# A change to a kernel

A Trainium2 kernel in raw Bass. Each change is traced through the code before it is run; then its result is given, and at the end why.

## The inputs

From the reference program:

~~~python
D_MODEL = 1024
BATCH = 1
SEQ = 256
DEPTH = 2
N_META = 16
GRID_W = 64
GLA_HEADS = 4
GLA_DK = 64
GLA_DV = 128
GLA_KEY = GLA_HEADS * GLA_DK
GLA_VAL = GLA_HEADS * GLA_DV
GLA_RANK = 16
GLA_TAU = 16.0
CHUNK = 64
ATT_HEADS = 8
ATT_KV_HEADS = 2
HEAD_DIM = 64
ATT_Q = ATT_HEADS * HEAD_DIM
ATT_KV = ATT_KV_HEADS * HEAD_DIM
Q_BLOCK = 128
ROPE_THETA = 10000.0
D_FF = 2816
EPS = 1e-6
IN_SIZES = (GLA_KEY, GLA_KEY, GLA_VAL, GLA_VAL, GLA_RANK, GLA_RANK,
            ATT_Q, ATT_KV, ATT_KV, D_MODEL, D_MODEL)
D_IN = sum(IN_SIZES)
SPLIT_POINTS = tuple(int(s) for s in np.cumsum(IN_SIZES)[:-1])
N_MIXERS = 2
N_CONV_LAYERS = (DEPTH + N_MIXERS - 1) // N_MIXERS
N_ATTN_LAYERS = DEPTH // N_MIXERS
CONV_WIDTH = 3
N_HEADS = 16
KV_LATENT = 128
N_IDX_HEADS = 8
IDX_DIM = 64
TOPK_MAX = 256
ATTN_IN_WIDTH = N_HEADS * KV_LATENT + KV_LATENT + N_IDX_HEADS * IDX_DIM + IDX_DIM + N_IDX_HEADS
N_BUCKETS = 32
MAX_DISTANCE = 128
N_GROUPS = 8
EXPERTS_PER_GROUP = 8
LN_EPS = 1e-5
def setup_inputs(seed=0):
    out = dict(first_inputs(seed))
    for name, value in second_inputs(seed + 1).items():
        if name != "x":
            out[name + "_2"] = value
    return out
def setup_inputs(seed=0):
    import zlib
    import numpy as np
    out = dict(_drawn_inputs(seed))
    spreads = {}
    factors = {'gla_gn': 3.408,
     'q_norm': 8.0,
     'k_norm': 8.0,
     'b_merge': 7.234,
     'kv_norm_g_2': 8.0,
     'kidx_ln_g_2': 6.977,
     'kidx_ln_b_2': 8.0,
     'router_bg_2': 8.0,
     'router_be_2': 8.0}
    for name, (base, spread) in spreads.items():
        noise = np.random.default_rng([zlib.crc32(name.encode()), seed]).standard_normal(out[name].shape)
        drawn = base * np.exp(spread * noise) if base else spread * noise
        out[name] = __import__('jax').numpy.asarray(drawn.astype(out[name].dtype))
    for name, factor in factors.items():
        out[name] = (out[name] * factor).astype(out[name].dtype)
    return out
~~~

## The kernel

This version passes the check below. Parts that the changes do not touch are left out, as marked.

~~~python
from contextlib import ExitStack
import numpy as np
import concourse.bass as bass
from concourse import mybir
ALU = mybir.AluOpType
ACT = mybir.ActivationFunctionType
AX = mybir.AxisListType
F32 = mybir.dt.float32
F32R = mybir.dt.float32r
I32 = mybir.dt.int32
P = 128
D = 1024
KD = D // P
SEQ, META = 256, 16
T = SEQ + META
TILES = [(0, 128), (128, 128), (256, 16)]
FF = 2816
NF = FF // P
# ... lines 19 to 22 left out
NH2 = 16
# ... lines 24 to 27 left out
NE = 64
SLOTS = 32
MORE = 16
NBLK = NE + MORE
GROUP = 4
NG0, NG = NE // GROUP, NBLK // GROUP
RING = 3
SLOT = 4096
HIGHS, CHUNK = 3, 1408
class Layout:
    def __init__(self):
        self.at, self.n = {}, 0
    def add(self, name, n):
        self.at[name] = (self.n, n)
        self.n += n
    def __call__(self, buf, name, rows=P):
        a, n = self.at[name]
# ... lines 45 to 55 stand in the diff
    s = Layout()
    for name, n in (("gains", 48), ("final", 8), ("gla_b", 8), ("gla_gn", 8), ("qn", 2), ("kn", 2),
                    ("bmerge", 32), ("convk", 24), ("kvg", 1), ("kig", 1), ("kib", 1), ("rb", 144),
                    ("ln1g", 16), ("ln1b", 16), ("ln2g", 16), ("ln2b", 16), ("rel", NH2), ("gla_w", 512)):
        s.add(name, n)
    return s
def constants():
# ... lines 63 to 69 left out
    put("ident", np.eye(P))
    put("ones", np.ones((P, P)))
    put("mean_d", np.full((P, P), 1.0 / D))
    put("mean128", np.full((P, P), 1.0 / 128))
    put("mean64", (p[:, None] // 64 == p[None] // 64) / 64.0)
# ... lines 75 to 80 left out
    put("swap", sw)
    put("before", p[:, None] < p[None])
    put("sum4", (p[:, None] % 32) == np.arange(32)[None])
    put("low", (p[:, None] % 64) <= np.arange(64)[None])
    put("high", (p[:, None] % 64) >= np.arange(64)[None])
# ... lines 86 to 115 left out
    put("blocks", np.tile(np.arange(MORE), (P, 1)))
    put("first", np.tile(SLOTS * np.arange(NE), (P, 1)))
    put("late", np.tile(SLOTS * (NE - 1 - np.arange(NE)), (P, 1)))
    put("groups", np.tile(GROUP * np.arange(MORE // GROUP), (P, 1)))
# ... lines 120 to 122 left out
        self.w13, self.w2, self.sel, self.g_full, self.xg, self.up, self.hs, self.t = w13, w2, sel, g_full, xg, up, hs, t
        self.sg, self.ht, self.y, self.ys, self.put, self.added, self.ps, self.ss = sg, ht, y, ys, put, added, ps, ss
class Steps:
    def __init__(self, eng, own):
        self.eng, self.own, self.sent, self.seen, self.last = eng, own, {}, {}, None
    def done(self, ins, sem=None):
        sem = sem or self.own
        self.sent[sem] = self.sent.get(sem, 0) + 1
        ins.then_inc(sem, 1)
        self.last = (sem, self.sent[sem])
    def settle(self):
        self.eng.wait_ge(*self.last)
    def need(self, sem, k=1):
        self.seen[sem] = self.seen.get(sem, 0) + k
        self.eng.wait_ge(sem, self.seen[sem])
def weight_plan(w):
    plan = []
    def rows(src, a=None, b=None):
# ... lines 141 to 152 left out
    def ffn(l, j):
        for g in range(NF // 2):
            def up(buf, g=g):
# ... lines 156 to 159 left out
        for c in range(4):
            for h in range(2):
                def down(buf, c=c, h=h):
# ... lines 163 to 201 left out
def chunk_plan(plan):
    chunks = []
    def add(label, view, k, cols):
        chunks.append((label, k, cols, view))
    for label, _ in plan:
        kind = label[0]
        if kind == "up":
            for ft in range(2):
                for m in range(2):
                    add(label, lambda buf, m=m, ft=ft: buf[:, 0:SLOT].rearrange(
                        "p (m k n) -> p m k n", m=2, k=KD)[:, m, :, ft * P:(ft + 1) * P], KD, P)
        elif kind == "down":
            for dt in range(2):
                add(label, lambda buf, dt=dt: buf[:, 0:11 * 256].rearrange(
                    "p (k n) -> p k n", k=11)[:, :, dt * P:(dt + 1) * P], 11, P)
        elif kind == "conv":
            for q in (1, 2, 0):
                add(label, lambda buf, q=q: buf[:, 0:KD * 384].rearrange(
                    "p (k n) -> p k n", k=KD)[:, :, q * P:(q + 1) * P], KD, P)
        elif kind == "pa":
            for kk in range(4):
                for x in (label, ("pb", label[1])):
                    add(x, lambda buf, kk=kk: buf[:, 0:SLOT].rearrange(
                        "p (k n) -> p k n", k=4)[:, :, kk * 2 * P:(kk + 1) * 2 * P], 4, 2 * P)
        elif kind in ("out", "convout", "d_q"):
            for m in range(4):
                add(label, lambda buf, m=m: buf[:, 0:SLOT].rearrange(
                    "p (k n) -> p k n", k=KD)[:, :, m * P:(m + 1) * P], KD, P)
        elif kind == "d_out":
            for m in range(2):
                for h in range(2):
                    add(label, lambda buf, m=m, h=h: buf[:, 0:SLOT].rearrange(
                        "p (k n) -> p k n", k=NH2)[:, KD * h:KD * h + KD, m * P:(m + 1) * P], KD, P)
# ... lines 235 to 240 stand in the diff
        twins = {}
        def sb(name, shape, dt=F32, twin=False):
# ... lines 243 to 246 left out
        def rounded(view):
            return bass.AP(tensor=twins[view.tensor.name], offset=view.offset, ap=view.ap)
        def part(view):
            return rounded(view).bitcast(F32)
        def sem(name):
            return ctx.enter_context(nc.semaphore(name))
        CST, SM = sb("CST", [P, CL.n]), sb("SM", [P, SL.n])
        H = sb("H", [P, KD, T])
# ... lines 255 to 258 left out
        IDS = sb("IDS", [1, MORE + 1], I32)
        RING_B = [sb(f"wring{i}", [P, SLOT], twin=True) for i in range(RING)]
        RING_B.append(sb("wring3", [P, HIGHS * CHUNK], twin=True))
        ARENA = sb("ARENA", [P, ARENA_N], twin=True)
        bank = [ctx.enter_context(nc.psum_tensor(f"bank{i}", [P, 512], F32)) for i in range(8)]
        X2, R2 = H[:, :, 0:SEQ], XN[:, :, 0:SEQ]
        def const(name, rows=P):
            return CL(CST, name, rows)
        def small(name, rows=P):
            return SL(SM, name, rows)
        class Arena:
            def __init__(self, start=0):
                self.n = start
            def __call__(self, *shape):
                n = int(np.prod(shape))
                v = ARENA[:, self.n:self.n + n]
                self.n += n
                assert self.n <= ARENA_N, self.n
                names = "abcd"[:len(shape)]
                kw = {names[i]: shape[i] for i in range(1, len(shape))}
                return v.rearrange(f"p ({' '.join(names)}) -> p {' '.join(names)}", **kw) if kw else v
        bank_full = {e: [sem(f"bank{b}_full_{e}") for b in range(8)] for e in ("act", "dve")}
        bank_free = {e: [sem(f"bank{b}_free_{e}") for b in range(8)] for e in ("act", "dve")}
        act_step, dve_step = sem("act_step"), sem("dve_step")
        w_ready = [sem(f"w_ready{i}") for i in range(RING)]
        half_used = sem("half_sum_done")
        wh_ready, wl_ready = sem("weights_high_ready"), sem("weights_low_ready")
# ... lines 286 to 292 stand in the diff
        x_tile = sem("x_tile")
        sq_ready = sem("sq_ready")
        std_ready = sem("std_ready")
        xn_ready = sem("xn_ready")
        silu_ready = sem("silu_ready")
        hid_ready = sem("hid_ready")
        a2d, a2p = sem("act_result_for_dve"), sem("act_result_for_pe")
        d2a, d2p = sem("dve_result_for_act"), sem("dve_result_for_pe")
        rows_done = sem("products_from_other_rows_done")
        pv_done = sem("values_product_done")
        gla_ready = sem("decayed_keys_ready")
        tbl_row, tbl_w, tbl_r = sem("bias_row_ready"), sem("bias_table_written"), sem("bias_table_read")
        ids_ready = sem("ids_ready")
        M = []
        for l in range(2):
            M.append(MoeSignals(
                w13=[sem(f"moe{l}_w13_ready{i}") for i in range(GROUP)],
                w2=[sem(f"moe{l}_w2_ready{i}") for i in range(GROUP)],
                **{k: sem(f"moe{l}_{name}") for k, name in (
                    ("sel", "select_ready"), ("g_full", "gather_full"), ("xg", "gathered"), ("up", "up_full"),
# ... lines 313 to 315 left out
        stored = sem("stored")
        plan = weight_plan(w)
        where, count, owner, n = {}, [0] * RING, [None] * RING, 0
        for label, view in plan:
            if view is None:
                where[label] = (0, 0, owner + [before_it])
# ... lines 322 to 326 left out
            where[label] = (s, count[s], owner[s])
            owner[s] = before_it = label
        chunks = chunk_plan(plan)
        def chunk_views(c):
            label, k, n, view = chunks[c]
            at = c % HIGHS * CHUNK
            high = RING_B[RING][:, at:at + k * n].rearrange("p (k n) -> p k n", k=k)
            return view(RING_B[where[label][0]]), high
        chunk_use = {}
        last_use = {}
# ... lines 337 to 343 stand in the diff
        PR, PT, ST1 = a(3, T), a(2, 3, 128), a(8, 4)
        GT, BC, EL = a(4, T), a(4, T), a(4, T)
        QB, XR = Arena(a.n)(6, T), Arena(a.n + 6 * T)(6, T)
# ... lines 347 to 352 left out
        a = Arena()
        CV_C, CV_U, CV_T, CV_V, CV_H = a(2, SEQ), a(2, SEQ + 2), a(2, SEQ), a(KD, SEQ), a(KD, SEQ)
        a = Arena()
        CK, CKN, CKT, KX, KN2, WI = a(SEQ), a(SEQ), a(2, P), a(SEQ), a(SEQ), a(2, 8)
        QI, Q2, O2 = a(4, SEQ), a(NH2, SEQ), a(NH2, SEQ)
        MSK = a(2, SEQ)
        SC, WK = Arena(a.n)(2, SEQ), Arena(a.n + 2 * SEQ)(2, SEQ)
        O2H = a(NH2, SEQ)
        BIAS0, BIAS1 = a(NH2, P), a(NH2, SEQ)
        RL, LG2, PR2, PT2, M8, ST2 = a(2, SEQ), a(2, SEQ), a(3, SEQ), a(2, 2, P), a(8), a(8, 4)
        a = Arena()
# ... lines 364 to 366 left out
        DG, ROWS, GS, PC, SLC, CMB = a(8, P), a(4, SEQ), a(2, P), a(GROUP), a(4), a(MORE)
# ... lines 368 to 383 left out
        def _(pe):
# ... lines 385 to 389 left out
            def products(b, reader, freer, groups):
                claim(b)
                for g in groups:
                    if g is None:
                        st.done(ins, rows_done)
                        st.settle()
                        continue
                    for i, (o, l, r) in enumerate(g):
                        ins = nc.tensor.matmul(o, l, r, start=(i == 0), stop=(i == len(g) - 1))
                st.done(ins, bank_full[reader][b])
                if freer:
                    held[b] = freer
# ... lines 402 to 405 left out
                    ins = nc.tensor.transpose(o, i, const("ident", n)[:, 0:n])
# ... lines 407 to 416 left out
            def split_sum(o, tiles, start=True, stop=True, before=None, cols=slice(0, P), again=False):
# ... lines 418 to 420 left out
                low, high = chunk_views(c)
# ... lines 422 to 439 left out
            def cols_of(label, n):
                return slot(label)[:, 0:KD * n].rearrange("p (k n) -> p k n", k=KD)
            def rows(x, n=T):
                return [x[:, k, 0:n] for k in range(KD)]
            def pairs(high, low, n, m=T):
                return [(high[:, k, 0:m], low[:, k, 0:m]) for k in range(n)]
            def column_means(b, wgt, tiles, reader):
                claim(b)
                for k, x in enumerate(tiles):
                    st.need(sq_ready)
                    ins = nc.tensor.matmul(bank[b][:, 0:x.shape[1]], const(wgt), x, start=(k == 0),
                                           stop=(k == len(tiles) - 1))
                st.done(ins, bank_full[reader][b])
            def rms_norm():
                column_means(7, "mean_d", rows(SQ), "act")
            def layer_norm(b):
                claim(b)
                for k in range(KD):
                    st.need(sum_tile)
                    ins = nc.tensor.matmul(bank[b][:, 0:SEQ], const("mean_d"), R2[:, k, :], start=(k == 0),
# ... lines 460 to 462 left out
                column_means(b + 1, "mean_d", rows(SQ, SEQ), "act")
                st.need(x_tile, KD)
            def ffn(l, j):
                rms_norm()
                tiles = pairs(SQ, XN, KD)
                for f in range(NF):
# ... lines 469 to 471 left out
                    for m, e in ((0, "act"), (1, "dve")):
                        claim(pair + m)
# ... lines 474 to 479 stand in the diff
                        for dt in range(2):
# ... lines 481 to 484 left out
                            ins = split_sum(bank[b][:, 0:T], tiles[h * 11:h * 11 + 11], start=(h == 0), stop=(h == 1),
                                            before=last_hidden if (c, h, dt) == (0, 1, 0) else None)
# ... lines 487 to 491 left out
            def gate_tile(l, g):
                v = cols_of(("gate", l, g // 4), 512)
                b, m = 6 + g % 2, g % 4
                products(b, "act", "act",
# ... lines 496 to 498 left out
            def mixer(l):
# ... lines 500 to 502 left out
                products(0, "dve", "dve",
                         [[(bank[0][32 * d:32 * d + 16, 0:T], v[:, k, 16 * d:16 * d + 16], x)
                           for k, x in enumerate(rows(XN))] for d in range(2)])
                for kv in range(2):
                    products(1 + kv, "act", "dve",
                             [[(bank[1 + kv][64 * half:64 * half + 64, 0:T], v[:, k, 32 + 64 * kv:96 + 64 * kv], x)
                               for k, x in enumerate(rows(XN))] for half in range(2)])
                products(3, "act", "act",
# ... lines 511 to 654 left out
                for h in range(4):
                    b = (0, 1, 6, 7)[h]
                    st.need(sq_ready)
                    products(b, "act", None, [[(bank[b][:, 0:T], const("mean128"), SQ[:, h, :])]])
                st.need(d2p)
# ... lines 660 to 667 left out
                            held[b] = "dve"
                st.need(d2p)
# ... lines 670 to 679 stand in the diff
                    for q, e in ((1, "act"), (2, "dve"), (0, "dve")):
                        split_products(3 * (k % 2) + q, e, pairs(SQ, XN, KD, SEQ))
                st.need(d2p, KD)
# ... lines 683 to 685 left out
            def attention():
                v = cols_of(("d_idx",), 200)
                xs = rows(X2, SEQ)
                products(0, "dve", "dve", [[(bank[0][:, 0:SEQ], v[:, k, 0:P], x) for k, x in enumerate(xs)]])
                products(1, "dve", "dve",
                         [[(bank[1][64 * half:64 * half + 64, 0:SEQ], v[:, k, P:P + 64], x)
                           for k, x in enumerate(xs)] for half in range(2)])
                products(2, "dve", "dve",
# ... lines 694 to 697 left out
                for m in range(4):
                    products(3 + m, "act", "act",
                             [[(bank[3 + m][:, 0:SEQ], v[:, k, m * P:(m + 1) * P], x) for k, x in enumerate(xs)]])
                used(("d_qi",))
                st.need(d2p)
                products(7, "dve", "dve", [[(bank[7][:, 0:SEQ], const("mean64"), KX)]])
                st.need(a2p)
                products(0, "act", None, [[(bank[0][:, 0:SEQ], const("mean128"), LG2[:, 0, :])]])
                st.need(a2p)
                products(1, "act", None, [[(bank[1][:, 0:SEQ], const("mean64"), LG2[:, 1, :])]])
                st.need(d2p)
# ... lines 709 to 712 left out
                st.need(d2p)
# ... lines 714 to 767 left out
            def experts(l):
# ... lines 769 to 804 left out
                def down(b, u, i):
# ... lines 806 to 824 left out
                def group(i):
                    peeled = isinstance(i, int)
                    gather(i)
                    for u in range(GROUP):
# ... lines 829 to 836 left out
                        ins.then_inc(m.up, 1)
                        if not (peeled and u == 0):
                            down(b - 1, (u - 1) % GROUP, i if u else i - 1)
                        pe.wait_ge(m.hs, b + 1)
                        atleast(pe, m.ht, b)
                        for f in range(4):
                            ins = nc.tensor.matmul(TURN[:, f * 32:f * 32 + 32], HS[:, f * P:(f + 1) * P], const("sum4"),
# ... lines 844 to 849 left out
                down(GROUP * n - 1, GROUP - 1, n - 1)
# ... lines 851 to 858 left out
                for b in range(4):
                    claim(b)
# ... lines 861 to 868 stand in the diff
                ffn(l, 1)
            rms_norm()
# ... lines 871 to 879 left out
        def _(act):
            st = Steps(act, act_step)
            A = nc.scalar.activation
            def mark(s):
                st.settle()
                st.done(act.nop(), s)
            def copy(out, b, view, s=None):
                st.need(bank_full["act"][b])
                st.done(A(out, view, ACT.Copy), s or bank_free["act"][b])
            progress = {"chunk": 0}
            def high_part():
# ... lines 891 to 896 left out
                w_, high = chunk_views(c)
                st.done(A(rounded(high), w_, ACT.Copy), wh_ready)
            def square(k, first=False):
                if not first:
                    st.need(h_tile)
                st.done(A(SQ[:, k, :], H[:, k, :], ACT.Square), sq_ready)
# ... lines 903 to 906 left out
            def deviation(out, b, eps, n, s):
                st.need(bank_full["act"][b])
                st.done(A(out, bank[b][:, 0:n], ACT.Sqrt, bias=const(eps)), s)
            def rms_norm(first=False):
# ... lines 911 to 916 stand in the diff
                for k in range(KD):
                    st.done(A(SQ[:, k, 0:SEQ], R2[:, k, :], ACT.Square), sq_ready)
                deviation(RS[:, 0:SEQ], b + 1, "eps_ln", SEQ, std_ready)
            def ffn(first=False, dense_next=False):
                rms_norm(first)
                split_input(XN)
                if first:
                    for _ in range(HIGHS):
                        high_part()
                for f in range(NF):
                    pair = 2 * (f % 2)
                    if f >= 2:
                        st.need(hid_ready)
                    st.need(bank_full["act"][pair])
# ... lines 931 to 936 stand in the diff
                        high_part()
                    if j >= 3 and (j - 1) % 4 >= 2:
                        square((j - 1) // 4 * 2 + (j - 1) % 4 - 2)
                square(KD - 1)
            def gate_tile(l, g):
                b, at = 6 + g % 2, l * 16 + g
                st.need(bank_full["act"][b])
                st.done(A((GA, GB)[g // 8][:, g % 8, :], bank[b][:, 0:T], ACT.Sigmoid,
                          bias=small("bmerge")[:, at:at + 1]), bank_free["act"][b])
# ... lines 946 to 951 stand in the diff
                    st.done(A(S2[:, i, :], bank[b][:, 0:T], ACT.Square), a2d)
                st.need(bank_full["act"][3])
# ... lines 954 to 958 left out
                for m in range(4):
                    copy(QK[:, m, :], m, bank[m][:, 0:T])
                for i in range(6):
                    deviation(S2[:, i, :], i, "eps_rms", T, a2d)
                for t, (a_, nt) in enumerate(TILES):
                    b = (6, 7, 6)[t]
                    copy(VA[0:nt, t, :], b, bank[b][0:nt, :])
# ... lines 966 to 970 left out
                st.done(A(EL, EL, ACT.Ln, bias=const("one")[:, 0:1]), a2d)
# ... lines 972 to 984 left out
                for n in range(len(units) + 2):
# ... lines 986 to 991 left out
                    if n >= 2 and units[n - 2][1] == 2 and units[n - 2][0] % 2 == 1:
# ... lines 993 to 997 left out
                        mark(o_made)
# ... lines 999 to 1005 left out
                for h in range(4):
                    deviation(SQ[:, 4 + h, :], (0, 1, 6, 7)[h], "eps_rms", T, a2d)
                for i in range(16):
                    high_part()
# ... lines 1010 to 1019 stand in the diff
                    b = 3 * (k % 2) + 1
                    st.need(bank_full["act"][b])
# ... lines 1022 to 1024 left out
                    mark(a2d)
# ... lines 1026 to 1030 left out
            def attention():
# ... lines 1032 to 1035 left out
                for m in range(4):
                    copy(QI[:, m, :], 3 + m, bank[3 + m][:, 0:SEQ])
                st.need(d2a)
                st.done(A(LG2[:, 1, :], KX, ACT.Square), a2p)
                deviation(LG2[:, 0, :], 0, "eps_rms", SEQ, a2d)
                deviation(LG2[:, 1, :], 1, "eps_ln", SEQ, a2d)
                copy(CKT, 2, bank[2][:, 0:SEQ].rearrange("p (a b) -> p a b", a=2))
                for _ in range(HIGHS):
                    high_part()
                for m in range(8):
                    copy(Q2[:, m, :], 3 + m % 4, bank[3 + m % 4][:, 0:SEQ])
# ... lines 1047 to 1051 left out
                for m in range(8, 16):
                    copy(Q2[:, m, :], 3 + m % 4, bank[3 + m % 4][:, 0:SEQ])
                    high_part()
                units = [(h, t) for h in range(NH2) for t in range(2)]
                for n in range(len(units) + 3):
# ... lines 1057 to 1066 left out
                    if n >= 3 and units[n - 3][1] == 1:
# ... lines 1068 to 1072 left out
                        mark(o_made)
                for _ in range(13):
                    high_part()
            def experts(l):
                for q in range(4):
                    copy(XTOK[:, q // 2, (q % 2) * 512:(q % 2) * 512 + 512], 4 + q, bank[4 + q][:, :])
# ... lines 1079 to 1081 left out
                for q, b in ((0, 3), (1, 0)):
                    copy(ROWS[:, 2 * q:2 * q + 2, :], b, bank[b][:, :].rearrange("p (a b) -> p a b", a=2))
                mark(a2d)
# ... lines 1085 to 1090 left out
                def group(i):
                    peeled = isinstance(i, int)
                    for u in range(GROUP):
                        b = GROUP * i + u
                        act.wait_ge(m.up, b + 1)
# ... lines 1096 to 1101 left out
                        A(SGM[:, :], TURN[:, 0:64], ACT.Silu).then_inc(m.sg, 1)
                group(0)
# ... lines 1104 to 1111 stand in the diff
                ffn(dense_next=True)
            rms_norm()
# ... lines 1114 to 1122 left out
        def _(dve):
            st = Steps(dve, dve_step)
            v = nc.vector
            TT, TS, STT = v.tensor_tensor, v.tensor_scalar, v.scalar_tensor_tensor
            def mark(s):
                st.settle()
                st.done(dve.nop(), s)
# ... lines 1130 to 1132 left out
            def bcast(x, n):
                return x.unsqueeze(1).to_broadcast([x.shape[0], n, x.shape[1]])
            def inner(x, n):
                return x.unsqueeze(2).to_broadcast([x.shape[0], x.shape[1], n])
            def normed_and_split(gain, at, out, s, n=T):
                st.need(std_ready)
                then(v.reciprocal(RS[:, 0:n], RS[:, 0:n]))
                for k in range(KD + 1):
                    if k < KD:
                        st.done(STT(out[:, k, 0:n], H[:, k, 0:n], small(gain)[:, at + k:at + k + 1], RS[:, 0:n],
# ... lines 1143 to 1147 left out
            def normed(gain, at, out, s, n=T):
                st.need(std_ready)
                then(v.reciprocal(RS[:, 0:n], RS[:, 0:n]))
                for k in range(KD):
                    st.done(STT(out[:, k, 0:n], H[:, k, 0:n], small(gain)[:, at + k:at + k + 1], RS[:, 0:n],
                                ALU.mult, ALU.mult), s)
            def layer_norm(b, gain, bias, i):
                st.need(bank_full["dve"][b])
                st.done(TT(R2, R2, bcast(bank[b][:, 0:SEQ], KD), ALU.subtract), d2a)
                mark(bank_free["dve"][b])
# ... lines 1158 to 1160 left out
                for k in range(KD):
                    at = i * KD + k
                    st.done(TS(X2[:, k, :], R2[:, k, :], small(gain)[:, at:at + 1], small(bias)[:, at:at + 1],
                               ALU.mult, ALU.add), x_tile)
            def sum_from(b, k):
                st.need(bank_full["dve"][b])
                st.done(STT(R2[:, k, :], X2[:, k, :], ALPHA, bank[b][:, 0:SEQ], ALU.mult, ALU.add), sum_tile)
                mark(bank_free["dve"][b])
            def ffn(l, j):
                normed_and_split("gains", (l * 3 + 2 * j) * KD, XN, xn_ready)
                for f in range(NF):
# ... lines 1172 to 1177 left out
                for c in range(4):
                    for dt in range(2):
                        b, k = (4 if c % 2 == 0 else 0) + dt, 2 * c + dt
                        st.need(bank_full["dve"][b])
                        st.done(STT(H[:, k, :], bank[b][:, 0:T], 0.5, H[:, k, :], ALU.mult, ALU.add), h_tile)
                        mark(bank_free["dve"][b])
# ... lines 1184 to 1189 stand in the diff
                st.done(v.tensor_copy(LR[32:48, :], bank[0][32:48, 0:T]), bank_free["dve"][0])
                for i, b in ((4, 1), (5, 2), (0, 4), (1, 5), (2, 6), (3, 7)):
                    st.need(a2d)
                    st.done(v.tensor_copy(QB[:, i, :], bank[b][:, 0:T]), bank_free["dve"][b])
                for i in range(4):
                    st.need(bank_full["dve"][4 + i])
                    st.done(TS(GT[:, i, :], bank[4 + i][:, 0:T], small("gla_b")[:, l * 4 + i:l * 4 + i + 1], None,
                               ALU.add), bank_free["dve"][4 + i])
                st.settle()
                st.done(TS(BC, GT, 0.0, None, ALU.min), d2a)
                for i in range(6):
                    st.need(a2d)
                    then(v.reciprocal(S2[:, i, :], S2[:, i, :]))
                    g = small("qn" if i < 4 else "kn")[:, l:l + 1]
                    st.done(STT(XR[:, i, :], QB[:, i, :], g, S2[:, i, :], ALU.mult, ALU.mult), d2p)
                st.settle()
                for i in range(6):
                    cos, sin = (const("cosq"), const("sinq")) if i < 4 else (const("cos"), const("sin"))
# ... lines 1208 to 1210 left out
                    st.done(TT(QR[:, i, :], QR[:, i, :], QB[:, i, :], ALU.add), None if i < 5 else d2p)
                st.need(a2d)
                then(TT(GT, BC, EL, ALU.subtract))
                then(TS(GT, GT, 1.0 / 16.0, None, ALU.mult))
                for i in range(4):
                    st.done(v.tensor_tensor_scan(BC[:, i, :], const("restart"), GT[:, i, :], 0.0, ALU.mult, ALU.add))
# ... lines 1217 to 1219 left out
                for i in range(4):
                    total = BC[:, i, 63:256:64].unsqueeze(2).to_broadcast([P, 4, 64])
# ... lines 1222 to 1232 left out
                for n in range(len(units) + 2):
# ... lines 1234 to 1244 left out
                    if n >= 2:
# ... lines 1246 to 1248 left out
                        src = bank[b][:, 0:256].rearrange("p (a b) -> p a b", a=2)
# ... lines 1250 to 1264 left out
                for s in range(4):
                    for d in range(2):
# ... lines 1267 to 1269 left out
                        src = bank[b][:, q * 256:q * 256 + 256]
                        free = bank_free["dve"][b] if q == 1 else None
                        if s == 0:
                            st.done(v.tensor_copy(ST[:, d, 0, :], src))
                        else:
                            c = s - 1 if d == 0 else 3 - s
                            for tile in range(2):
                                cs = slice(tile * P, tile * P + P)
                                st.done(STT(ST[:, d, s, cs], ST[:, d, s - 1, cs], DEC[:, 2 * d + tile, c:c + 1],
                                            src[:, cs], ALU.mult, ALU.add), free if tile else None)
                    st.settle()
                for h in range(4):
                    st.need(a2d)
                    then(v.reciprocal(SQ[:, 4 + h, :], SQ[:, 4 + h, :]))
                    g = small("gla_gn")[:, l * 4 + h:l * 4 + h + 1]
# ... lines 1285 to 1288 left out
                    st.done(TT(rounded(AT[:, h, :]), AT[:, h, :], part(ATH[:, h, :]), ALU.subtract),
                            None if h < 3 else d2p)
                for k in range(KD):
# ... lines 1292 to 1298 left out
                    st.done(TT(rounded(GA[:, k, :]), GA[:, k, :], part(GAH[:, k, :]), ALU.subtract),
                            None if k < KD - 1 else d2p)
                for k in range(KD):
                    b = 4 + k % 4
# ... lines 1303 to 1312 stand in the diff
                    u, o, t0 = CV_U[:, k % 2, :], CV_V[:, k, :], CV_T[:, k % 2, :]
                    b = 3 * (k % 2)
                    w_ = [small("convk")[:, j * KD + k:j * KD + k + 1] for j in range(3)]
# ... lines 1316 to 1319 left out
                    mark(d2a)
                    then(TS(t0, u[:, 0:SEQ], w_[0], None, ALU.mult))
# ... lines 1322 to 1326 left out
                    st.done(TT(rounded(o), o, part(CV_H[:, k, :]), ALU.subtract), d2p)
                for k in range(KD):
                    sum_from(6 + k % 2, k)
            def attention():
                mark(x_made)
                st.need(bank_full["dve"][0])
                st.done(v.tensor_copy(CK, bank[0][:, 0:SEQ]), d2a)
                mark(bank_free["dve"][0])
                st.need(bank_full["dve"][1])
                st.done(v.tensor_copy(KX, bank[1][:, 0:SEQ]), d2p)
                mark(bank_free["dve"][1])
                st.need(bank_full["dve"][2])
                st.done(TS(WI, bank[2][:, 0:16].rearrange("p (a b) -> p a b", a=2), 8.0 ** -0.5, None, ALU.mult),
# ... lines 1340 to 1342 left out
                mark(bank_free["dve"][7])
# ... lines 1344 to 1358 left out
                for t in range(2):
                    ns = P * (t + 1)
                    sc, wk = SC[:, t, 0:ns], WK[:, t, 0:ns]
                    for r in range(TOPK // 8):
                        src = sc if r == 0 else wk
# ... lines 1364 to 1369 left out
                dve.wait_ge(tbl_r, 16 * 8)
# ... lines 1371 to 1402 left out
            def experts(l):
# ... lines 1404 to 1441 left out
                then(v.tensor_tensor_scan(CNT[:, 1, :], const("one"), CNT[:, 0, :], 0.0, ALU.mult, ALU.add))
# ... lines 1443 to 1472 left out
                def select(i, done_before):
                    atleast(dve, m.ss, done_before)
                    atleast(dve, m.g_full, 2 * i)
                    for t in range(2):
                        TS(GS[:, t, :], const("iota"), SLC[:, t:t + 1], None, ALU.is_equal).then_inc(m.ss, 1)
                    dve.wait_ge(m.ss, done_before + 2)
                    for t in range(2):
                        ins = STT(GS[:, t, :], const("iota"), SLC[:, 2 + t:3 + t], GS[:, t, :], ALU.is_equal, ALU.add)
                    ins.then_inc(m.sel, 1)
                    dve.wait_ge(m.sel, i + 1)
                    TS(SLC, SLC, float(-GROUP * SLOTS), None, ALU.add).then_inc(m.ss, 1)
                select(0, 0)
                def group(i):
                    for half in range(2):
                        dve.wait_ge(m.g_full, 2 * i + half + 1)
                        if half == 0:
                            atleast(dve, m.up, GROUP * i)
# ... lines 1490 to 1505 left out
                    TS(PC, PC, float(GROUP * SLOTS), None, ALU.add).then_inc(m.ss, 1)
                group(0)
# ... lines 1508 to 1515 stand in the diff
                ffn(l, 1)
            normed_and_split("final", 0, H, x_tile, SEQ)
# ... lines 1518 to 1525 left out
            layer_norm(0, "ln2g", "ln2b", 1)
# ... lines 1527 to 1537 stand in the diff
                    low, high = chunk_views(c)
                    pool.wait_ge(wh_ready, c + 1)
                    st.done(nc.gpsimd.tensor_tensor(rounded(low), low, part(high), ALU.subtract), wl_ready)
            n_q, n_out = (len([c for c in chunks if c[0][0] == kind]) for kind in ("d_q", "d_out"))
            at = len(chunks) - n_q - n_out
            def low_outputs(o, high, n):
                for h in range(n):
                    st.need(o_made)
                    st.done(nc.gpsimd.tensor_tensor(rounded(o[:, h, :]), o[:, h, :], part(high[:, h, :]),
                                                    ALU.subtract), xl_ready)
# ... lines 1548 to 1565 stand in the diff
            low_outputs(O2, O2H, NH2)
# ... lines 1567 to 1575 stand in the diff
                    sp.dma_start(v[:, :, j, :], w[name][l][bass.ds(e, 1)].rearrange("o (k p) n -> p (o k) n", p=P)
                                 ).then_inc(M[l].w13[u], 16)
            def load_w2(l, u, e):
                sp.dma_start(W2B[:, u, :].rearrange("p (k n) -> p k n", k=2),
                             w["exp_w2_2"][l][bass.ds(e, 1)].rearrange("o (k p) n -> p (o k) n", p=P)
                             ).then_inc(M[l].w2[u], 16)
            def expert_weights(l, i, own):
                for u in range(GROUP):
                    b = GROUP * i + u
                    e = b if own else sp.value_load(IDS[0:1, bass.ds(b - NE, 1)], min_val=0, max_val=NE - 1)
                    sp.wait_ge(M[l].up, b - GROUP + 1)
                    load_w13(l, u, e)
                    sp.wait_ge(M[l].y, b - GROUP + 1)
                    load_w2(l, u, e)
            done_moe = 0
            for label, view in plan:
                s, _, before = where[label]
                if view is None:
                    l = label[1]
                    sp.dma_start(RW[:, :, 0:8], w["router_wg_2"][l].rearrange("(k p) n -> p k n", p=P)
                                 ).then_inc(rw_ready, 16)
                    sp.dma_start(RW[:, :, 8:72], w["router_we_2"][l].rearrange("(k p) n -> p k n", p=P)
                                 ).then_inc(rw_ready, 16)
                    first = before
                    for u in range(GROUP):
                        sp.wait_ge(*last_use[first[u]])
                        load_w13(l, u, u)
                    if l == 0:
                        sp.wait_ge(*last_use["down", 1, 1, 3, 1])
                    for u in range(GROUP):
                        load_w2(l, u, u)
                    with sp.Fori(1, NG0) as i:
                        expert_weights(l, i, own=True)
                    sp.wait_ge(ids_ready, l + 1)
                    n = NG0 + sp.value_load(IDS[0:1, MORE:MORE + 1], min_val=0, max_val=NG - NG0)
                    with sp.Fori(NG0, NG) as i:
                        with sp.If(i < n):
                            expert_weights(l, i, own=False)
                    sp.wait_ge(M[l].y, GROUP * n)
                    continue
                if before is not None:
# ... lines 1617 to 1622 stand in the diff
BIG_INPUTS = ["ffn_w_gate", "ffn_w_up", "ffn_w_down", "w_in", "w_pa", "w_pb", "w_out", "conv_w_in_2", "conv_w_out_2",
              "attn_w_in_2", "attn_w_out_2", "router_wg_2", "router_we_2", "exp_w1_2", "exp_w3_2", "exp_w2_2"]
def pack_smalls(x):
# ... lines 1626 to 1649 left out
    put("rel", x["rel_bias_2"])
# ... lines 1651 to 1655 left out
def kernel(**inputs):
# ... lines 1657 to 1660 left out
    h0 = np.concatenate([x["x"][0], x["meta_tokens"]], axis=0).T.reshape(KD, P, T).transpose(1, 0, 2)
    arrays = {"cst": constants(), "smalls": pack_smalls(x), "h0": np.ascontiguousarray(h0)}
# ... lines 1663 to 1669 stand in the diff
    got = np.asarray(r.results[0]["out"])
    return np.ascontiguousarray(got.transpose(2, 1, 0).reshape(1, SEQ, D))
~~~

## The check

Each version is built for the chip and then run in the instruction-level simulator with its race detector on. The run must end, and the outputs must be finite and agree with the reference within bounds. A version can fail by a data race, a semaphore race, a deadlock, NaN or inf, wrong values, a read of memory that it has not written, or a refusal by the build. The simulator fills memory that was never written with NaN and refuses most reads of bytes that still belong to an earlier tile.

## Change 1, to the kernel above

~~~diff
--- before.py
+++ after.py
@@ -45,11 +45,11 @@
         return buf[0:rows, a:a + n]
 def const_layout():
     c = Layout()
-    for name, n in (("ident", 128), ("ones", 128), ("mean_d", 128), ("mean128", 128), ("mean64", 128),
-                    ("swap", 128), ("before", 128), ("sum4", 32), ("low", 64), ("high", 64),
+    for name, n in (("mean_d", 128), ("eps_rms", 1), ("eps_ln", 1), ("ident", 128), ("ones", 128), ("mean128", 128),
+                    ("mean64", 128), ("swap", 128), ("before", 128), ("sum4", 32), ("low", 64), ("high", 64),
                     ("cos", T), ("sin", T), ("cosq", T), ("sinq", T), ("restart", T),
                     ("causal", 512), ("future", 512), ("onehot", 384), ("rev8", 8), ("steps8", 8), ("iota", 128),
-                    ("row32", 1), ("eps_rms", 1), ("eps_ln", 1), ("one", 64), ("blocks", MORE), ("first", NE), ("late", NE), ("groups", 4)):
+                    ("row32", 1), ("one", 64), ("blocks", MORE), ("first", NE), ("late", NE), ("groups", 4)):
         c.add(name, n)
     return c
 def small_layout():
@@ -235,6 +235,8 @@
     return chunks
 GATE_STEPS = [n for n in range(24) if n % 3 != 2]
 ARENA_N = 24200
+CST_FIRST = 130
+ROW = 384
 def build_model(nc, w, cst_dram, small_dram, h0_dram, table_dram, out_dram):
     CL, SL = const_layout(), small_layout()
     with ExitStack() as ctx:
@@ -286,7 +288,8 @@
         x_made, xh_ready, xl_ready = sem("split_input_ready"), sem("input_high_ready"), sem("input_low_ready")
         xa_ready, o_made = sem("attention_input_high_ready"), sem("head_output_ready")
         x_at = {}
-        loaded = sem("loaded")
+        h_loaded, norm_loaded, small_loaded = sem("h_loaded"), sem("norm_constants_loaded"), sem("smalls_loaded")
+        cst_loaded = sem("constants_loaded")
         rw_ready = sem("router_weights_ready")
         h_tile = sem("h_tile")
         sum_tile = sem("sum_tile")
@@ -337,7 +340,7 @@
         a = Arena()
         HID, SG = a(NF, T), a(2, T)
         HIDH = Arena(a.n)(NF, T)
-        BROW, BBUF = a(NH2, 384), a(NH2, 384)
+        BROW = a(ROW)
         a = Arena()
         QK, VA, RA, LR, VB = a(4, T), a(3, 512), a(4, T), a(T), a(3, 128)
         QR, GA, GB, BT, AT = a(6, T), a(KD, T), a(KD, T), a(4, T), a(4, T)
@@ -474,6 +477,8 @@
                         ins = split_sum(bank[pair + m][:, 0:T], tiles,
                                         before=(lambda k: st.need(xn_ready)) if f == 0 and m == 0 else None)
                         chunk_done(ins, bank_full[e][pair + m])
+                if (l, j) == (0, 0):
+                    bias_rows()
                 tiles = pairs(HIDH, HID, NF)
                 for c in range(4):
                     for h in range(2):
@@ -670,10 +675,8 @@
                 for k in range(KD):
                     split_products(4 + k % 4, "dve", pairs(GAH, GA, KD))
             def bias_rows():
-                for h in range(NH2):
-                    st.need(d2p)
-                    products(h % 2, "act", "act",
-                             [[(bank[h % 2][:, 0:384], const("ones", 32), BROW[0:32, h, :])]])
+                pe.wait_ge(cst_loaded, 16)
+                products(6, "act", "act", [[(bank[6][0:NH2, 0:ROW], small("rel", 32), const("onehot", 32))]])
             def convolution():
                 st.need(x_tile, KD)
                 for k in range(KD):
@@ -861,8 +864,7 @@
                 for k in range(KD):
                     turns(4 + k % 4, "dve", "dve",
                           [(bank[4 + k % 4][:, t * P:(t + 1) * P], YT[:, t, k * P:(k + 1) * P]) for t in range(2)])
-            pe.wait_ge(loaded, 48)
-            bias_rows()
+            pe.wait_ge(norm_loaded, 16)
             for l in range(2):
                 ffn(l, 0)
                 mixer(l)
@@ -911,6 +913,7 @@
                 if first:
                     for k in range(KD):
                         square(k, True)
+                    act.wait_ge(norm_loaded, 16)
                 deviation(RS[:, :], 7, "eps_rms", T, std_ready)
             def layer_norm(b):
                 st.need(d2a)
@@ -931,6 +934,9 @@
                     st.done(A(SG[:, f % 2, :], bank[pair][:, 0:T], ACT.Silu), silu_ready)
                     high_part()
                     high_part()
+                if first:
+                    copy(BROW[0:NH2, :], 6, bank[6][0:NH2, 0:ROW])
+                    mark(tbl_row)
                 st.need(hid_ready, 2)
                 for j in range(16):
                     if j < 13 or dense_next:
@@ -946,6 +952,8 @@
             def mixer(l):
                 rms_norm()
                 if l == 0:
+                    act.wait_ge(cst_loaded, 16)
+                    act.wait_ge(small_loaded, 16)
                     act.wait_ge(tbl_w, 16)
                 for i, b in ((4, 1), (5, 2)):
                     st.need(bank_full["act"][b])
@@ -1010,10 +1018,6 @@
                     if i > KD:
                         square(i - KD - 1)
                 square(KD - 1)
-            def bias_rows():
-                for h in range(NH2):
-                    copy(BBUF[:, h, :], h % 2, bank[h % 2][:, 0:384])
-                mark(tbl_row)
             def convolution():
                 split_input(H, SEQ)
                 for k in range(KD):
@@ -1104,8 +1108,7 @@
                 rows_out(GROUP * own_and_more(act, l, group) - 1)
                 for b in range(4):
                     copy(YT[:, b // 2, b % 2 * 512:b % 2 * 512 + 512], b, bank[b][:, :])
-            act.wait_ge(loaded, 48)
-            bias_rows()
+            act.wait_ge(h_loaded, 16)
             for l in range(2):
                 ffn(first=(l == 0))
                 mixer(l)
@@ -1184,6 +1187,7 @@
             def mixer(l):
                 normed("gains", (l * 3 + 1) * KD, XN, xn_ready)
                 if l == 0:
+                    dve.wait_ge(cst_loaded, 16)
                     dve.wait_ge(tbl_w, 16)
                 st.need(bank_full["dve"][0])
                 st.done(v.tensor_copy(LR[0:16, :], bank[0][0:16, 0:T]))
@@ -1303,10 +1307,6 @@
                     st.need(bank_full["dve"][b])
                     st.done(TT(H[:, k, :], bank[b][:, 0:T], H[:, k, :], ALU.add), h_tile)
                     mark(bank_free["dve"][b])
-            def bias_rows():
-                for h in range(NH2):
-                    st.done(TS(BROW[0:32, h, :], const("onehot", 32), small("rel", 32)[:, h:h + 1], None, ALU.mult),
-                            d2p)
             def convolution():
                 st.done(v.memset(CV_U[:, :, 0:2], 0.0))
                 for k in range(KD):
@@ -1508,8 +1508,8 @@
                 own_and_more(dve, l, group)
                 for k in range(KD):
                     sum_from(4 + k % 4, k)
-            dve.wait_ge(loaded, 48)
-            bias_rows()
+            dve.wait_ge(h_loaded, 16)
+            dve.wait_ge(small_loaded, 16)
             for l in range(2):
                 ffn(l, 0)
                 mixer(l)
@@ -1527,11 +1527,6 @@
             x_at["end"] = st.sent[x_tile]
         @block.gpsimd
         def _(pool):
-            skew = P * 513
-            pool.wait_ge(tbl_row, 1)
-            pool.dma_start(table_dram[:, 0:skew].rearrange("h (p x) -> p h x", x=513)[:, :, 0:384], BBUF
-                           ).then_inc(tbl_w, 16)
-            pool.wait_ge(tbl_w, 16)
             st = Steps(pool, None)
             def low_parts(first, n):
                 for c in range(first, first + n):
@@ -1548,18 +1543,26 @@
             done = 0
             for l in range(2):
                 n_ffn = len([c for c in chunks if c[0][0] in ("up", "down") and c[0][1:3] == (l, 0)])
-                low_parts(done, n_ffn)
+                if l == 0:
+                    low_parts(0, 48)
+                    pool.wait_ge(tbl_row, 1)
+                    pool.dma_start(table_dram, BROW[0:NH2, :]).then_inc(tbl_w, 16)
+                    low_parts(48, n_ffn - 48)
+                else:
+                    low_parts(done, n_ffn)
                 low_outputs(BT, BTH, 4)
                 n_mixer = len([c for c in chunks if c[0][0] in ("pa", "pb", "out") and c[0][1] == l])
                 low_parts(done + n_ffn, n_mixer + n_ffn)
                 done += 2 * n_ffn + n_mixer
             low_parts(done, at - done)
+            pool.wait_ge(tbl_w, 16)
             pool.wait_ge(x_tile, x_at["attention"])
             for h in range(0, NH2, 4):
                 for t, dst in ((0, BIAS0), (1, BIAS1)):
                     n = P * (t + 1)
-                    src = table_dram[h:h + 4, 0:P * 512].rearrange("h (p x) -> p h x", x=512)
-                    pool.dma_start(dst[:, h:h + 4, :], src[:, :, 255 - P * t:255 - P * t + n]).then_inc(tbl_r, 16)
+                    src = bass.AP(tensor=table_dram.tensor, offset=h * ROW + 255 - P * t,
+                                  ap=[[-1, P], [ROW, 4], [1, n]])
+                    pool.dma_start(dst[:, h:h + 4, :], src).then_inc(tbl_r, 16)
             st.need(xa_ready)
             st.done(nc.gpsimd.tensor_tensor(rounded(R2), X2, part(SQ[:, :, 0:SEQ]), ALU.subtract), xl_ready)
             low_parts(at, n_q + HIGHS)
@@ -1567,9 +1570,9 @@
             low_parts(at + n_q + HIGHS, n_out - HIGHS)
         @block.sync
         def _(sp):
-            sp.dma_start(CST[:, :], cst_dram).then_inc(loaded, 16)
-            sp.dma_start(SM[:, :], small_dram).then_inc(loaded, 16)
-            sp.dma_start(H[:, :, :], h0_dram).then_inc(loaded, 16)
+            sp.dma_start(H[:, :, :], h0_dram).then_inc(h_loaded, 16)
+            sp.dma_start(CST[:, 0:CST_FIRST], cst_dram[:, 0:CST_FIRST]).then_inc(norm_loaded, 16)
+            sp.dma_start(SM[:, :], small_dram).then_inc(small_loaded, 16)
             def load_w13(l, u, e):
                 v = RING_B[u][:, 0:SLOT].rearrange("p (k m n) -> p k m n", k=KD, m=2)
                 for j, name in enumerate(("exp_w1_2", "exp_w3_2")):
@@ -1617,6 +1620,8 @@
                     sp.wait_ge(*last_use[before])
                 for dst, src in view(RING_B[s]):
                     sp.dma_start(dst, src).then_inc(w_ready[s], 16)
+                if label == ("up", 0, 0, 0):
+                    sp.dma_start(CST[:, CST_FIRST:CL.n], cst_dram[:, CST_FIRST:CL.n]).then_inc(cst_loaded, 16)
             sp.wait_ge(x_tile, x_at["end"])
             sp.dma_start(out_dram, X2).then_inc(stored, 16)
             sp.wait_ge(stored, 16)
@@ -1663,7 +1668,7 @@
     arrays.update({f"in_{n}": np.ascontiguousarray(x[n]) for n in BIG_INPUTS})
     drams = {n: nc.dram_tensor(n, a.shape, F32, kind="ExternalInput").ap() for n, a in arrays.items()}
     w = {n: drams[f"in_{n}"] for n in BIG_INPUTS}
-    table = nc.dram_tensor("bias_table", (NH2, P * 513), F32, kind="Internal").ap()
+    table = nc.dram_tensor("bias_table", (NH2, ROW), F32, kind="Internal").ap()
     out = nc.dram_tensor("out", (P, KD, SEQ), F32, kind="ExternalOutput").ap()
     build_model(nc, w, drams["cst"], drams["smalls"], drams["h0"], table, out)
     r = run_bass_kernel_spmd(nc, [arrays], core_ids=[0])
~~~

### Trace

1. The hunks in order.
- const_layout: mean_d, eps_rms and eps_ln move to the front of CST.
- New constants CST_FIRST = 130 and ROW = 384.
- Semaphore `loaded` is split into h_loaded, norm_loaded, small_loaded and cst_loaded.
- Arena: `BROW = a(ROW)` replaces two [16, 384] buffers.
- PE: `bias_rows()` is called inside ffn(0,0) after the up stage, as one product into bank 6. Its start waits norm_loaded.
- ACT: norm_loaded wait inside the first rms_norm, bank 6 copied to BROW before the down stage, mark(tbl_row), and new waits in mixer 0. Its old bias_rows is removed and its start waits h_loaded.
- DVE: cst_loaded wait in mixer 0, bias_rows removed, start waits h_loaded and small_loaded.
- Pool: the table write moves to after 48 low parts, and the table read becomes a hand-built pattern.
- SP: H is loaded first, CST in two pieces, the second after the first weight entry.
- The DRAM table becomes [16, 384].

2. Constant split. mean_d occupies 0..127, eps_rms 128, eps_ln 129, so 130 columns are in the first DMA. The first FFN uses `const("mean_d")` on PE (after norm_loaded) and `const("eps_rms")` on ACT (after norm_loaded, before `deviation`). Both lie inside 130. The late columns start at 130, and the two DMAs write disjoint bytes.

3. Who orders SM and H? DVE waits h_loaded and small_loaded before `normed_and_split` reads gains and H. ACT waits h_loaded before the squares. PE reads SQ after sq_ready. In bias_rows PE reads `small("rel", 32)` with only cst_loaded waited. Is SM landed? PE has already consumed xn_ready in the first up product, and DVE sends that after its small_loaded wait. The order is transitive. Each load semaphore receives exactly one DMA of 16, so no count is shared, which is what the Trainium skill's DMA page asks for.

4. Late constants. PE takes cst_loaded in bias_rows, ahead of every later ident, mean128 or sum4 use. ACT and DVE take it in mixer 0, and the ACT rms_norm ahead of that wait uses eps_rms only. Pool reads no CST in the printed lines. This closes.

5. The new product. lhsT is SM [32, 16], rhs is onehot [32, 384], out is bank 6 [16, 384], 1536 bytes and within one bank. Before: ones.T @ (onehot * rel[:, h]) per head. Now row h is the sum over r of rel[r, h] * onehot[r, x], the same number. Bank 6 is not used by the FFN stages: up uses 0..3, down uses 4, 5, 0, 1, and the norm uses 7. `products(6, "act", "act")` raises bank_full act 6, and ACT's `copy` waits it and raises bank_free act 6. The handshake holds.

6. Table addressing. Element address is h*384 + 255 - 128t - p + x. For t=0 it spans 255-127=128 to 255+127=382. For t=1 it spans 127-127=0 to 127+255=382. Both stay in the row of 384. Old skewed pitch: the address p*512+255-128t+x in rows of 513 is column 255-128t+x-p of row p; the same value. The read follows `pool.wait_ge(tbl_w, 16)`, so the DRAM write has landed.

7. Does the Pool placement deadlock? ACT makes 3 high parts, then 2 per f for 22 trips, 47 in all: chunks 0..46. Up takes 44 chunks, so 44, 45, 46 are down chunks. Pool's low_parts(0, 48) ends on chunk 47, whose wh_ready reaches 48 from the first j trip of the down loop. That trip comes after the BROW copy and tbl_row, and needs hid_ready and PE's progress, neither of which needs Pool beyond chunk 46. Pool then passes tbl_row. No cycle is visible.

8. BROW storage. The arena lines are:
`HID, SG = a(NF, T), a(2, T)`, `HIDH = Arena(a.n)(NF, T)`, `BROW = a(ROW)`.
HID takes 22*272 = 5984 columns, SG 544, so a.n = 6528. HIDH is allotted by a fresh Arena object, which leaves a.n at 6528, and covers 6528..12511. BROW therefore covers 6528..6911: all of HIDH tile 0 (272 columns) and 112 columns of tile 1, on partitions 0..15. Could the old code do this safely? There BROW (6528..12671) overlapped HIDH too, but it was filled and consumed before the first FFN, and the DMA source BBUF began at 12672, past HIDH.

9. Is HIDH live when ACT now writes BROW? PE sets `tiles = pairs(HIDH, HID, NF)` for the down stage and reads tiles 0..10 at h=0 of each c. The DVE lines that fill HIDH are left out, but hid_ready gates f >= 2 in ACT, and PE needs tiles 0 and 1 as down inputs. ACT writes `copy(BROW[0:NH2, :], 6, ...)` after the whole f loop. So live inputs of the down products are overwritten.

10. Does anything order PE's read and ACT's write? ACT's write waits bank_full act 6, raised by PE's bias product. PE then proceeds to chunk 44 (c=0, h=0, dt=0), reading HIDH tile 0. The only `before` hook, last_hidden, is at (0, 1, 0), later. The inputs of chunk 44 come from ACT's high part 44 and Pool's low part 44, both ahead of the BROW copy. PE has no printed wait on tbl_row, nor on bank_free act 6 before the mixer. The engines run independently, as the Trainium skill's overview states, and unsynchronised access to the same memory is a hazard. The pair is unordered.

11. Could the twin tensors separate the bytes? `rounded(view)` keeps the offset in the twin. Separate copies of ARENA (96,800 bytes per partition) and of the rings (49,152 + 16,896) would need about 325,000 bytes, above the 224 KiB the SBUF page gives. The twins share bytes, so the conflict is real.

12. Later trips. From chunk 47 on, the wh_ready chain orders PE after the copy, so for those down products (c=1 and on) the bytes hold bias values in place of HIDH on 16 partitions: a fault in any schedule. The race at chunks 44 to 46 comes first.

13. Weighing. Load splitting, the bias algebra, the skewed read and the Pool order all hold. The fault is ACT's BROW write over HIDH against PE's down reads. The race detector is expected to report it before any output is compared.

Verdict before the run: it fails with a data race (chance of passing: 4 in 100).

### Result

The version was refused by the build.

~~~text
ValueError: I-19386: neuron-cc cannot compile the DMA traced at kernel.py:1565. Its source access pattern on bias_table is [[-1, 128], [384, 4], [1, 128]] ([step, count] in elements, after Bass reshaped it to match the other side), starting at element 255. Dim 0 has a step of -1, and only a later dim may step backwards through DRAM. Issue one DMA for each step of dim 0, or copy in forward order and reorder afterwards (a matmul with a flipped identity reverses the partitions of finite values).
  line 1674, in kernel: r = run_bass_kernel_spmd(nc, [arrays], core_ids=[0])
~~~

## Trying a fix

The message refuses the first bias read (h=0, t=0): start 255, counts 128, 4, 128. The change's `ap=[[-1, P], [ROW, 4], [1, n]]` puts the step of -1 on the partitions, dim 0, where no backward step may stand; t=1 has the same step. Step 6 checked only addresses. A repair must give partition p its row shifted by p with forward steps. Writing each row 128 times at pitch 513 and reading at pitch 512 does that: p*512 + 255 - 128t + x is column 255 - 128t - p + x of copy p, within 0..382. One DMA can repeat the 16 rows of `BROW` with a step of 0. Steps 8 to 12 also found `BROW` at 6528 over `HIDH`, 6528..12511; it has to start at 12512.

~~~diff
--- before.py
+++ after.py
@@ -341,5 +341,5 @@
         HID, SG = a(NF, T), a(2, T)
         HIDH = Arena(a.n)(NF, T)
-        BROW = a(ROW)
+        BROW = Arena(a.n + NF * T)(ROW)
         a = Arena()
         QK, VA, RA, LR, VB = a(4, T), a(3, 512), a(4, T), a(T), a(3, 128)
@@ -1547,5 +1547,6 @@
                     low_parts(0, 48)
                     pool.wait_ge(tbl_row, 1)
-                    pool.dma_start(table_dram, BROW[0:NH2, :]).then_inc(tbl_w, 16)
+                    pool.dma_start(table_dram.rearrange("h (p x) -> h p x", x=513)[:, :, 0:ROW],
+                                   BROW[0:NH2, :].unsqueeze(1).to_broadcast([NH2, P, ROW])).then_inc(tbl_w, 16)
                     low_parts(48, n_ffn - 48)
                 else:
@@ -1561,7 +1562,6 @@
                 for t, dst in ((0, BIAS0), (1, BIAS1)):
                     n = P * (t + 1)
-                    src = bass.AP(tensor=table_dram.tensor, offset=h * ROW + 255 - P * t,
-                                  ap=[[-1, P], [ROW, 4], [1, n]])
-                    pool.dma_start(dst[:, h:h + 4, :], src).then_inc(tbl_r, 16)
+                    src = table_dram[h:h + 4, 0:P * 512].rearrange("h (p x) -> p h x", x=512)
+                    pool.dma_start(dst[:, h:h + 4, :], src[:, :, 255 - P * t:255 - P * t + n]).then_inc(tbl_r, 16)
             st.need(xa_ready)
             st.done(nc.gpsimd.tensor_tensor(rounded(R2), X2, part(SQ[:, :, 0:SEQ]), ALU.subtract), xl_ready)
@@ -1669,5 +1669,5 @@
     drams = {n: nc.dram_tensor(n, a.shape, F32, kind="ExternalInput").ap() for n, a in arrays.items()}
     w = {n: drams[f"in_{n}"] for n in BIG_INPUTS}
-    table = nc.dram_tensor("bias_table", (NH2, ROW), F32, kind="Internal").ap()
+    table = nc.dram_tensor("bias_table", (NH2, P * 513), F32, kind="Internal").ap()
     out = nc.dram_tensor("out", (P, KD, SEQ), F32, kind="ExternalOutput").ap()
     build_model(nc, w, drams["cst"], drams["smalls"], drams["h0"], table, out)
~~~

All eight reads regain the forward pattern that passed before, and every element they touch is written. The write still makes 16*128 = 2048 runs of 384 elements, as before. `BROW` ends at 12896, below 24200, and the `tbl_w` waits in mixer 0 keep it until the DMA has read it. The new risks are the step-0 source on the SBUF side and a fault in the split loads that a left-out line could hide; neither looks likely. Chance of passing: 82 in 100.

The patched version passed the check.

The pass confirms that the forward reads build and give the right values, and that the repeated `BROW` source is accepted; it was not run on a chip. The patch cures the fault for the check. It gives up the compact [16, 384] table, though not the single product. Moving `BROW` was never tested alone. "Step 6 checked only addresses" is false: it also checked values and `tbl_w`. Any free start past `HIDH` would serve `BROW`. The skewed table is not the only repair either: the message names one DMA for each step of dim 0, or a copy in forward order that is reordered afterwards.

## Why change 1 failed

The message carries the deciding rule: neuron-cc accepts a backward step through DRAM in a later dim, not in dim 0. The old code met it by keeping the skew in the DRAM table. The difference of one element between the two pitches did the shifting, and every step of the read was positive.

On a chip. The build refuses this version, so no program exists and nothing reaches a chip.

The trace in hindsight. Step 6 went wrong. It computed the reach of the hand-built read correctly (128 to 382, and 0 to 382) and closed on bounds, values and `tbl_w`. It never asked whether the build accepts a negative step as the outermost dim of a DRAM source. That -1 is in the printed diff, where the old code had only forward steps, so a legality check of the new operand would have met it first.

Steps 8 to 10 describe a second fault: ACT fills `BROW` while the down stage still reads `HIDH`. The arithmetic supports it, though parts of `split_sum` and of the lines that allocate the twins are left out, and no run showed it, since the build refused the version first and the patched version moves `BROW` to 12512 as well.

Step 12 misnames the racing chunks. Chunks 46 and 47 are h=1 and read tiles 11 to 21, so before c=1 only 44 and 45 touch tiles 0 and 1. Step 13 repeated that the skewed read holds and expected the race detector to report first, though a build refusal precedes any run.

To carry over. When a DMA is to step backwards through DRAM, check that the backward step is not in dim 0 of the pattern as Bass reshapes it to match the other side, as well as checking the addresses that it reaches.
